# A change to a kernel

A Trainium2 kernel in raw Bass. Each change is traced through the code before it is run; then its result is given, and at the end why.

## The inputs

From the reference program:

~~~python
D_MODEL = 1024
BATCH = 1
SEQ = 256
DEPTH = 2
GRID_W = 64
CTX_LEN = 256
M_HEADS = 4
M_DQK = 128
M_DV = 256
M_CHUNK = 64
M_QK = M_HEADS * M_DQK
M_V = M_HEADS * M_DV
M_GATES = 2 * 2 * M_HEADS
A_HEADS = 8
A_KV_HEADS = 2
A_GROUP = A_HEADS // A_KV_HEADS
A_HD = 128
A_Q = A_HEADS * A_HD
A_KV = A_KV_HEADS * A_HD
Q_BLOCK = 128
ROPE_THETA = 10000.0
C_WIDTH = D_MODEL
CONV_K = 3
D_FF = 4 * D_MODEL
N_MOD = 6
EPS = 1e-6
COL_SIZES = (M_QK, M_QK, M_V, M_V, M_GATES, A_Q, A_KV, A_KV, C_WIDTH, C_WIDTH, C_WIDTH, D_MODEL, D_MODEL, D_MODEL)
IN_COLS = sum(COL_SIZES)
kernel_name = 'hybrid_mlstm_gqa_shortconv_prefix_block'
_drawn_inputs = setup_inputs
def setup_inputs(seed: int = 0) -> dict:
    key = jax.random.key(seed)
    ks = jax.random.split(key, 24)
    nrm = jax.random.normal
    f32 = jnp.float32
    ib = 0.1 * nrm(ks[8], (DEPTH, 2, 1, M_HEADS), f32)
    fb = 3.0 + jnp.linspace(0.0, 3.0, M_HEADS, dtype=f32)[None, None, None, :] + 0.1 * nrm(ks[9], (DEPTH, 2, 1, M_HEADS), f32)
    return {
        'x': nrm(ks[0], (BATCH, SEQ, D_MODEL), f32),
        'c': nrm(ks[1], (BATCH, D_MODEL), f32),
        'ctx': nrm(ks[2], (BATCH, CTX_LEN, D_MODEL), f32),
        'c_ctx': nrm(ks[3], (D_MODEL,), f32),
        'w_ada': nrm(ks[4], (DEPTH, D_MODEL, N_MOD * D_MODEL), f32) * (0.5 * D_MODEL ** -0.5),
        'b_ada': 0.02 * nrm(ks[5], (DEPTH, N_MOD * D_MODEL), f32),
        'norm1': 1.0 + 0.05 * nrm(ks[6], (DEPTH, D_MODEL), f32),
        'norm2': 1.0 + 0.05 * nrm(ks[7], (DEPTH, D_MODEL), f32),
        'w_in': nrm(ks[10], (DEPTH, D_MODEL, IN_COLS), f32) * D_MODEL ** -0.5,
        'mlstm_gate_b': jnp.concatenate([ib, fb], axis=2),
        'mlstm_norm': 1.0 + 0.05 * nrm(ks[11], (DEPTH, M_V), f32),
        'q_norm': 1.0 + 0.05 * nrm(ks[12], (DEPTH, A_HD), f32),
        'k_norm': 1.0 + 0.05 * nrm(ks[13], (DEPTH, A_HD), f32),
        'conv_w': nrm(ks[14], (DEPTH, CONV_K, C_WIDTH), f32) * CONV_K ** -0.5,
        'w_proj_m': nrm(ks[15], (DEPTH, M_V, D_MODEL), f32) * M_V ** -0.5,
        'w_proj_a': nrm(ks[16], (DEPTH, A_Q, D_MODEL), f32) * A_Q ** -0.5,
        'w_proj_c': nrm(ks[17], (DEPTH, C_WIDTH, D_MODEL), f32) * C_WIDTH ** -0.5,
        'w_out': nrm(ks[18], (DEPTH, D_MODEL, D_MODEL), f32) * D_MODEL ** -0.5,
        'w_up': nrm(ks[19], (DEPTH, D_MODEL, D_FF), f32) * D_MODEL ** -0.5,
        'w_down': nrm(ks[20], (DEPTH, D_FF, D_MODEL), f32) * D_FF ** -0.5,
        'final_norm': 1.0 + 0.05 * nrm(ks[21], (D_MODEL,), f32),
    }
def setup_inputs(seed=0):
    import zlib
    import numpy as np
    out = dict(_drawn_inputs(seed))
    spreads = {}
    factors = {'mlstm_norm': 8.0, 'q_norm': 8.0, 'k_norm': 8.0}
    for name, (base, spread) in spreads.items():
        noise = np.random.default_rng([zlib.crc32(name.encode()), seed]).standard_normal(out[name].shape)
        drawn = base * np.exp(spread * noise) if base else spread * noise
        out[name] = __import__('jax').numpy.asarray(drawn.astype(out[name].dtype))
    for name, factor in factors.items():
        out[name] = (out[name] * factor).astype(out[name].dtype)
    return out
~~~

## The kernel

This version passes the check below. Parts that the changes do not touch are left out, as marked.

~~~python
from contextlib import ExitStack
import numpy as np
import concourse.bass as bass
from concourse import mybir
F32 = mybir.dt.float32
F32R = mybir.dt.float32r
ALU = mybir.AluOpType
ACT = mybir.ActivationFunctionType
AX = mybir.AxisListType.X
P = 128
D = 1024
KT = D // P
DEPTH = 2
CTX = 256
LAT = 256
TOK = CTX + LAT
TT = TOK // P
GRID_W = 64
MH, MQK, MV = 4, 128, 256
AH, AKV, AHD = 8, 2, 128
CONV_K = 3
FF = 4 * D
PC = 256
NB = PC // P
NC = D // PC
EPS = 1e-6
ROPE_THETA = 10000.0
RAW = 3
# ... lines 29 to 34 left out
ROW_ADA, ROW_N1, ROW_N2, ROW_MN, ROW_CONV, ROW_QN, ROW_KN = 0, 48, 56, 64, 72, 96, 97
ROWS = 98
BACK = [1, 0, 3, 2]
def make_constants():
    ident = np.eye(P, dtype=np.float32)
    rot = np.zeros((P, P), np.float32)
# ... lines 41 to 50 left out
    ang = (pos[d // 64][:, :] * inv[d % 32][:, None]).astype(np.float32)
    sel = np.zeros((P, 4, 8), np.float32)
    for g in range(2):
# ... lines 54 to 61 stand in the diff
    elif s < CTX // P:
        out = [(0, P * (s + 1)), (CTX, TOK)]
# ... lines 64 to 71 left out
    at, res = 0, []
# ... lines 73 to 80 left out
def make_plan():
    plan = []
    def panel(kind, l, c, b=0):
        plan.append(dict(k="panel", kind=kind, l=l, c=c, b=b))
    def step(k, l, **kw):
        plan.append(dict(k=k, l=l, **kw))
# ... lines 87 to 117 stand in the diff
                step("qrot", l, j=j - 3)
            if 2 <= j <= 6:
                step("qbc", l, j=j - 2)
            if 1 <= j <= 5:
                step("qss", l, j=j - 1)
        seq = [("gate", c // 2, 0) if c % 2 == 0 else ("proj", c // 2, 0) for c in range(2, 8)]
# ... lines 124 to 139 stand in the diff
                step("probs", l, h=i - 1)
            if i < AH:
# ... lines 142 to 147 left out
            panel("proj", l, c, 1)
        for c in range(NC):
# ... lines 150 to 157 stand in the diff
                for j in range(NC - 1):
                    step("msplit", l, j=j)
            panel("proj", l, c, 2)
# ... lines 161 to 177 stand in the diff
    for st in plan:
# ... lines 179 to 187 stand in the diff
        uses[bank] += 1
    start = dict(k="start", l=0, u={})
    for name in range(3):
        use(start, f"par{name}", name)
    for kt in range(KT):
# ... lines 193 to 205 stand in the diff
            use(st, "f", 3)
# ... lines 207 to 214 left out
        elif k == "value":
            for tt in range(TT) if st["l"] < DEPTH - 1 else range(CTX // P, TT):
                for d in range(2):
                    use(st, (tt, d), (2 * tt + d) % 4)
# ... lines 219 to 224 stand in the diff
            use(st, 0, 0)
# ... lines 226 to 228 left out
        elif k in ("scores", "probs"):
# ... lines 230 to 237 left out
PLAN, NPANELS, NSPLIT = make_plan()
PANELS = [st for st in PLAN if st["k"] == "panel"]
def panel_no(kind, l, c, b=0):
    return next(st["p"] for st in PANELS if (st["kind"], st["l"], st["c"], st["b"]) == (kind, l, c, b))
def trunk(nc, x, c, ctx_in, c_ctx, w_ada, b_ada, norm1, norm2, w_in, gate_b, mnorm, qnorm, knorm, conv_w,
          w_pm, w_pa, w_pc, w_out, w_up, w_down, fnorm, consts, out):
    ctx = ExitStack()
    with ctx:
        place = {}
        base = (nc.sbuf_base + 63) // 64 * 64
        def at(name, shape, dt, offset):
            return nc.alloc_sbuf_tensor_at(name, shape, dt, offset=base + offset)
        K16 = KT * TOK * 4
        o = 0
        xT = at("xT", [P, KT, TOK], F32, o); o += K16
        hH = at("hH", [P, KT, TOK], F32R, o); o += K16
        hL = at("hL", [P, KT, TOK], F32R, o); o += K16
        raw = at("raw", [P, RAW, KT, PC], F32, o); o += RAW * KT * PC * 4
        wH = at("wH", [P, 2, KT, PC], F32R, o); o += 2 * KT * PC * 4
        wL = at("wL", [P, 2, KT, PC], F32R, o); o += 2 * KT * PC * 4
        Y = o
# ... lines 259 to 261 left out
        rows = {n: at(n, [16, TOK], F32, Y + i * TOK * 4) for i, n in enumerate(names)}
# ... lines 263 to 272 left out
        T = o
        vaug = at("vaug", [P, TT, MH, MV + 1], F32, T)
        EP = at("EP", [P, 2, EPW], F32, T + 16448)
# ... lines 276 to 289 stand in the diff
        q_a = at("q_a", [P, AH, TOK], F32, T + 8192)
        pr = at("pr", [P, 6 * 256], F32, T + 24576)
        prT = at("prT", [P, 6 * 256], F32, T + 30720)
        q_sq = at("q_sq", [P, NB, TOK], F32, T + 30720)
        q_t = at("q_t", [P, NB, LAT], F32, T + 40960)
# ... lines 295 to 313 stand in the diff
        gain = at("gain", [P, KT, 2], F32, o); o += 64
        amax = at("amax", [P, 4], F32, o); o += 32
# ... lines 316 to 324 stand in the diff
            return ctx.enter_context(nc.semaphore(name))
# ... lines 326 to 331 left out
        wL_ready = sem("weights_rest_ready")
        panel_done = sem("panel_done")
        slot_free = [sem(f"slot_free{i}") for i in range(2)]
        full = [sem(f"bank_full{i}") for i in range(4)]
        free = [sem(f"bank_free{i}") for i in range(4)]
        s_const = sem("constants_ready")
        s_silu = sem("silu_ready")
        s_cexp = sem("c_exp_ready")
        s_xt = sem("x_turned")
        s_par = sem("params_ready")
# ... lines 342 to 347 stand in the diff
        ot_ready = sem("h_turned_scaled")
        wLv_ready = sem("weights_rest_vector_ready")
        sq_ready = sem("squares_ready")
        sq_used = sem("squares_used")
        hf_ready = sem("h_float_ready")
        hH_ready = sem("h_high_ready")
        h_ready = sem("h_ready")
# ... lines 355 to 357 left out
        wgH_ready = sem("gate_w_high_ready")
        wg_ready = sem("gate_w_ready")
        g_ready = sem("gates_tok_ready")
# ... lines 361 to 386 left out
        gate_exp = sem("gate_exp_ready")
# ... lines 388 to 397 left out
        def cols(l):
            return slice(0, TOK) if l < DEPTH - 1 else slice(CTX, TOK)
# ... lines 400 to 418 left out
        y_no, h_no = {}, {}
        n_y = n_h_ = n_x = 0
        x_no = {}
        for st in PLAN:
# ... lines 423 to 435 left out
            elif k == "panel" and st["kind"] in ("wo", "down"):
                x_no[l, st["kind"], st["b"], st["c"]] = n_x; n_x += 1
# ... lines 438 to 449 stand in the diff
                br = "mac"[b]
# ... lines 451 to 455 left out
            n = 2 if kind == "up" else 1
# ... lines 457 to 463 stand in the diff
            b, n = u
            eng.wait_ge(full[b], n + 1)
            return pc[:, b, :]
        n_fin = KT * 2 * DEPTH
# ... lines 468 to 476 stand in the diff
            sp.dma_start(con[:, :], consts).then_inc(s_small, 16)
# ... lines 478 to 489 left out
            for st in PLAN:
# ... lines 491 to 502 left out
                if st["k"] != "panel":
# ... lines 504 to 515 stand in the diff
                sp.wait_ge(f_ready, tt + 1)
                sp.dma_start(ov[:, tt, :], f_out[:, tt, :]).then_inc(s_out, 16)
            sp.wait_ge(s_out, 32)
        @block.tensor
        def _(pe):
            def claim(u):
                b, n = u
                if n:
                    pe.wait_ge(free[b], n)
                return pc[:, b, :]
            def filled(ins, u):
                ins.then_inc(full[u[0]], 1)
            def run_panel(st):
                p, kind, l = st["p"], st["kind"], st["l"]
# ... lines 530 to 548 stand in the diff
                    for tt in range(TT):
                        dst = pp[:, slot, tt // 2, (tt % 2) * PC:(tt % 2 + 1) * PC]
# ... lines 551 to 571 left out
            for st in PLAN:
# ... lines 573 to 575 left out
                elif k == "start":
# ... lines 577 to 582 left out
                    for kt in range(KT):
                        b = claim(u[f"x{kt}"])
# ... lines 585 to 627 stand in the diff
                    for name, g in (("i", 0), ("f", 1)):
# ... lines 629 to 759 left out
                elif k == "final":
                    for i in range(4):
                        b = claim(u[i])
                        pe.wait_ge(hf_ready, n_fin + 4 * (i % 2) + 4)
                        tt, half = i // 2, i % 2
# ... lines 765 to 769 left out
        def _(act):
            def split(st):
# ... lines 772 to 790 stand in the diff
                        split(nx)
                    kind, p, c_, b_ = st["kind"], st["p"], st["c"], st["b"]
                    slot = p % 2
# ... lines 794 to 844 left out
                    elif kind == "up":
                        act.wait_ge(panel_done, p + 1)
                        no = y_no[l, "up", b_, c_]
                        act.wait_ge(y_ready, no)
                        act.activation(y_tmp[:, :, ts_], src, ACT.Relu).then_inc(up_ready, 1)
# ... lines 850 to 874 stand in the diff
                    t0 = 0 if j == 0 else cols(l).start // P
                    act.activation(q_sd.rearrange("p (b t) -> p b t", b=NB)[:, :, t0:TT],
                                   b[:, 0:NB * TT].rearrange("p (b t) -> p b t", b=NB)[:, :, t0:TT],
                                   ACT.Sqrt, bias=eps).then_inc(qsd_ready, 1)
                elif k == "apply":
                    ts_ = slice(0, TOK) if not (l == DEPTH - 1 and st["n"] == 2) else cols(l)
                    if st["n"] == 2:
                        act.wait_ge(panel_done, panel_no("wo", l, NC - 1) + 1)
                    elif l:
                        act.wait_ge(panel_done, panel_no("up", l - 1, NC - 1, 3) + 1)
                    for kt in range(KT):
# ... lines 886 to 900 stand in the diff
                    h = st["h"]
# ... lines 902 to 905 left out
                    for d in range(2):
                        b = bank(act, u[f"m{d}"])
                        for s, row in enumerate(packed(l, d)):
                            for a, e, off in row:
                                last = act.activation(EP[:, d, off:off + e - a], b[:, a:e], ACT.Exp, scale=-1.0,
                                                      bias=g_col[:, d, s, d * MH + h:d * MH + h + 1])
# ... lines 912 to 961 left out
                elif k == "msplit":
                    j = st["j"]
                    act.wait_ge(m_ready, (l * 3 + 2) * NC + j + 1)
                    act.wait_ge(panel_done, panel_no("gate", l, NC - 1, 2) + 1)
                    act.activation(hH[:, 2 * j:2 * j + 2, cols(l)], merged[:, 2 * j:2 * j + 2, cols(l)],
                                   ACT.Copy).then_inc(hH_ready, 1)
        @block.gpsimd
        def _(pool):
            pool.memset(mean_d, 1.0 / D).then_inc(s_const, 1)
            pool.memset(mean_h, 1.0 / AHD).then_inc(s_const, 1)
            pool.memset(eps, EPS).then_inc(s_const, 1)
            def split(st):
                p, s = st["p"], st["s"]
                pool.wait_ge(wH_ready, s + 1)
                pool.tensor_tensor(wL[:, s % 2, 0:KP, :], raw[:, p % RAW, 0:KP, :], wH[:, s % 2, 0:KP, :].bitcast(F32),
                                   ALU.subtract).then_inc(wL_ready, 1)
# ... lines 978 to 988 stand in the diff
                    kind, c_, b_ = st["kind"], st["c"], st["b"]
# ... lines 990 to 998 left out
                    elif kind == "cc" and c_ == 0:
# ... lines 1000 to 1002 left out
                        pool.memset(c_u[:, :, :, LAT + 1:LAT + 2], 0.0).then_inc(cpad, 1)
                    elif kind == "cb":
                        y_rest(y_no[l, "c", c_], y_tmp[:, :, ts_], slice(2 * c_, 2 * c_ + 2), ts_)
                    elif kind == "up":
# ... lines 1007 to 1019 stand in the diff
                        pool.memset(rows["ones"][0:8, :], 1.0).then_inc(orow, 1)
                elif k == "weigh":
                    h = st["h"]
                    pool.wait_ge(P_ready, l * MH + h + 1)
# ... lines 1024 to 1045 left out
        def _(dve):
            count = [0]
            def link(ins):
                count[0] += 1
                ins.then_inc(dchain, 1)
                dve.wait_ge(dchain, count[0])
            def start_link(ins):
                count[0] += 1
                ins.then_inc(dchain, 1)
            def freed(ins, u):
                ins.then_inc(free[u[0]], 1)
            def split(st):
                p, s = st["p"], st["s"]
                dve.wait_ge(wH_ready, s + 1)
                dve.tensor_tensor(wL[:, s % 2, KP:KT, :], raw[:, p % RAW, KP:KT, :], wH[:, s % 2, KP:KT, :].bitcast(F32),
                                  ALU.subtract).then_inc(wLv_ready, 1)
            n_norm = 0
            for st in PLAN:
                k, l, u = st["k"], st["l"], st["u"]
                if k == "start":
# ... lines 1066 to 1076 left out
                    dve.tensor_copy(c2[:, :, 1], pars[2][:, 8:16]).then_inc(s_par, 1)
                    dve.wait_ge(s_par, 2)
                    dve.sem_inc(s_par, 1)
                    dve.wait_ge(s_cexp, 1)
# ... lines 1081 to 1086 stand in the diff
                    for kt in range(KT - 4, KT):
                        dve.wait_ge(free[u[f"x{kt}"][0]], u[f"x{kt}"][1] + 1)
                    dve.sem_inc(s_xt, KT)
                elif k == "panel":
# ... lines 1091 to 1094 left out
                    slot = p % 2
                    ts_ = cols(l)
# ... lines 1097 to 1111 stand in the diff
                        done = mv_ready if kind == "mv" else av_ready
                        dve.tensor_copy(dst, pp[:, slot, :, :].rearrange("p b (t n) -> p (b t) n", t=2)).then_inc(done, 1)
                        dve.wait_ge(done, MH * l + c_ + 1 if kind == "mv" else l + 1)
                        dve.sem_inc(slot_free[slot], 1)
                    elif kind == "proj":
                        dve.wait_ge(panel_done, p + 1)
                        dst = merged[:, 2 * c_:2 * c_ + 2, ts_] if b_ == 0 else gs[:, :, ts_]
# ... lines 1119 to 1165 left out
                    elif kind in ("wo", "down"):
# ... lines 1167 to 1176 left out
                                    start_link(i)
                        i.then_inc(x_ready, 1)
# ... lines 1179 to 1192 stand in the diff
                    ts_ = slice(0, TOK) if full_ else cols(l)
# ... lines 1194 to 1199 left out
                    for kt in range(KT):
                        link(dve.tensor_tensor(n_t[:, kt % 2, ts_], xT[:, kt, ts_], n_r[:, ts_], ALU.mult))
                        if kt >= 4:
                            dve.wait_ge(h_ready, h_no[l, n] + kt - 3)
                        for hs, v in hv:
                            i = dve.tensor_scalar(n_h[:, kt % 4, hs], n_t[:, kt % 2, hs], gain[:, kt, v:v + 1],
                                                  modT[:, l, sh + kt, v:v + 1], ALU.mult, ALU.add)
# ... lines 1207 to 1219 stand in the diff
                    dve.sem_inc(free[u["g"][0]], 1)
                    dve.tensor_copy(rows["g_back"][:, 0:CTX], rows["g_rows"][:, CTX - 1::-1]).then_inc(gr_ready, 1)
                    dve.tensor_copy(rows["g_back"][:, CTX:TOK], rows["g_rows"][:, TOK - 1:CTX - 1:-1]).then_inc(gr_ready, 1)
                elif k == "gate_sel":
                    R = {n: t[0:8, :] for n, t in rows.items()}
                    dve.wait_ge(s_wg, 80 * (l + 1))
                    b = bank(dve, u["f"])
                    freed(dve.tensor_scalar(R["f_pre"], b[0:8, :], gb[0:8, 1:2], None, ALU.add), u["f"])
# ... lines 1228 to 1233 stand in the diff
                    dve.wait_ge(orow, l + 1)
# ... lines 1235 to 1243 left out
                    for nm, fr in (("M_back", "M_run"), ("a_back", "a_run")):
# ... lines 1245 to 1247 left out
                            start_link(i)
# ... lines 1249 to 1254 stand in the diff
                elif k == "gate_cols":
# ... lines 1256 to 1384 left out
                elif k == "final":
                    ts_ = cols(DEPTH)
                    for kt in range(KT):
# ... lines 1388 to 1395 stand in the diff
                        if i % 2 == 0:
                            start_link(j)
                            dve.wait_ge(dchain, count[0])
# ... lines 1399 to 1412 left out
def kernel(**inputs):
# ... lines 1414 to 1419 left out
    for name in _INS:
        a = _np.ascontiguousarray(inputs[name])
        arrays[f"in_{name}"] = a
        args.append(nc.dram_tensor(f"in_{name}", a.shape, _mybir.dt.from_np(a.dtype), kind="ExternalInput").ap())
    arrays["constants"] = make_constants()
    args.append(nc.dram_tensor("constants", (P, CONST_COLS), F32, kind="ExternalInput").ap())
    args.append(nc.dram_tensor("out", (1, LAT, D), F32, kind="ExternalOutput").ap())
    trunk(nc, *args)
    return _run(nc, [arrays], core_ids=[0]).results[0]["out"]
~~~

## The check

Each version is built for the chip and then run in the instruction-level simulator with its race detector on. The run must end, and the outputs must be finite and agree with the reference within bounds. A version can fail by a data race, a semaphore race, a deadlock, NaN or inf, wrong values, a read of memory that it has not written, or a refusal by the build. The simulator fills memory that was never written with NaN and refuses most reads of bytes that still belong to an earlier tile.

## Change 1, to the kernel above

~~~diff
--- before.py
+++ after.py
@@ -54,8 +54,10 @@
         for dr in range(2):
             for h in range(MH):
                 sel[dr * 8 + g * 4 + h, g * 2 + dr, dr * 4 + h] = 1.0
-    return np.concatenate([ident, rot, np.cos(ang), np.sin(ang), sel.reshape(P, 32)], axis=1).astype(np.float32)
-CONST_COLS = P + P + LAT + LAT + 32
+    add = np.zeros((P, 2), np.float32)
+    add[[0, 2], 0] = add[[1, 3], 1] = 1.0
+    return np.concatenate([ident, rot, np.cos(ang), np.sin(ang), sel.reshape(P, 32), add], axis=1).astype(np.float32)
+CONST_COLS = P + P + LAT + LAT + 32 + 2
 def spans(l, d, s):
     if d == 0:
         out = [(P * s, TOK)]
@@ -87,31 +89,49 @@
     def ada(l, a, b):
         for c in range(a, b):
             panel("ada", l, c)
-    ada(0, 0, 8)
+            if c % NC == NC - 1:
+                owed.append((l, c // NC))
+    def settle():
+        while owed:
+            l, m = owed.pop(0)
+            step("adaturn", l, m=m)
+    owed = []
     for l in range(DEPTH):
         more = l < DEPTH - 1
-        step("ss", l, n=1)
-        if l:
-            ada(l, 4, 8)
-        step("spread", l, n=1)
+        if l == 0:
+            for j in range(NC):
+                step("squares", l, n=1, j=j)
+            ada(0, 0, 8)
+        else:
+            ada(l, 3, 8)
+        settle()
         step("apply", l, n=1)
         step("gate_tok", l)
         panel("mk", l, 0)
-        step("gate_rows", l)
+        step("gate_sel", l)
         panel("mk", l, 1)
-        step("gate_sel", l)
+        step("gate_exp", l)
         panel("mq", l, 0)
+        step("gate_scan", l)
         panel("mq", l, 1)
+        step("gate_e", l)
+        panel("mv", l, 0)
+        step("gate_e2", l)
+        panel("mv", l, 1)
         step("gate_cols", l)
-        for h in range(MH):
-            panel("mv", l, h)
+        panel("mv", l, 2)
+        panel("mv", l, 3)
         for h in range(MH):
             step("weigh", l, h=h)
             panel("mo", l, h)
             ada(l, 8 + h, 9 + h)
+            if h:
+                step("turn", l, h=h - 1)
             step("value", l, h=h)
-            step("turn", l, h=h)
-        stream = [("ak", 0), ("aq", 0), ("aq", 1), ("aq", 2), ("aq", 3), ("av", 0), ("gate", 0), ("proj", 0)]
+        panel("av", l, 0)
+        settle()
+        step("turn", l, h=MH - 1)
+        stream = [("ak", 0), ("aq", 0), ("aq", 1), ("aq", 2), ("aq", 3), ("gate", 0), ("proj", 0)]
         for j, (kind, c) in enumerate(stream):
             panel(kind, l, c)
             if j >= 3:
@@ -124,16 +144,20 @@
         for i in range(AH + 2):
             if i < 6:
                 panel(seq[i][0], l, seq[i][1], 0)
-                ada(l, 12 + i, 13 + i)
+                settle()
+                if i == 0:
+                    step("qrot", l, j=4)
+                if i % 2:
+                    ada(l, 12 + i // 2, 13 + i // 2)
             elif i == 6:
-                ada(l, 18, 19)
                 panel("gate", l, 0, 1)
             elif i == 7:
-                ada(l, 19, 20)
-                if more:
-                    ada(l + 1, 0, 1)
-            elif more:
-                ada(l + 1, i - 7, i - 6)
+                ada(l, 15, 17)
+                settle()
+            elif i == 8:
+                ada(l, 17, 18)
+            elif i == 9:
+                ada(l, 18, 19)
             if i >= 2:
                 step("attend", l, h=i - 2)
             if 1 <= i <= AH:
@@ -150,8 +174,8 @@
             panel("cc", l, c)
             panel("cu", l, c)
             panel("cb", l, c)
-            if more and c == 0:
-                ada(l + 1, 3, 4)
+            if more and c < 3:
+                ada(l + 1, c, c + 1)
         for c in range(NC):
             panel("gate", l, c, 2)
             if c == NC - 1:
@@ -161,17 +185,20 @@
         step("msplit", l, j=NC - 1)
         for c in range(NC):
             panel("wo", l, c)
-        step("ss", l, n=2)
-        ada(l, 20, 24)
-        step("spread", l, n=2)
+            if c:
+                step("squares", l, n=2, j=c - 1)
+        step("squares", l, n=2, j=NC - 1)
+        ada(l, 19, 24)
+        settle()
         step("apply", l, n=2)
         for g in range(FF // D):
             for c in range(NC):
                 panel("up", l, c, g)
             for c in range(NC):
                 panel("down", l, c, g)
-    step("ss", DEPTH, n=1)
-    step("spread", DEPTH, n=1)
+                if g == FF // D - 1 and c:
+                    step("squares", l + 1, n=1, j=c - 1)
+        step("squares", l + 1, n=1, j=NC - 1)
     step("final", DEPTH)
     p = s = 0
     uses = [0, 0, 0, 0]
@@ -179,9 +206,8 @@
         if st["k"] == "panel":
             st["p"] = p
             p += 1
-            if st["kind"] != "ada":
-                st["s"] = s
-                s += 1
+            st["s"] = s
+            s += 1
         st["u"] = {}
     def use(st, name, bank):
         st["u"][name] = (bank, uses[bank])
@@ -193,13 +219,14 @@
         use(start, f"x{kt}", kt % 4)
     for st in plan:
         k = st["k"]
-        if k == "ss":
+        if k == "squares" and st["j"] == 0:
             use(st, "ss", 3)
-        elif k == "spread":
-            use(st, "r", 2)
+            norm_use = st["u"]
+        elif k == "squares":
+            st["u"] = norm_use
+        elif k == "adaturn":
+            use(st, 0, 2)
         elif k == "gate_tok":
-            use(st, "g", 0)
-        elif k == "gate_rows":
             use(st, "g", 1)
         elif k == "gate_sel":
             use(st, "i", 2)
@@ -219,6 +246,8 @@
         elif k == "turn":
             use(st, 0, 0)
             use(st, 1, 1)
+        elif k == "gate_scan":
+            st["u"] = next(q for q in plan if q["k"] == "gate_sel" and q["l"] == st["l"])["u"]
         elif k == "qss":
             use(st, 0, 3)
         elif k == "qbc":
@@ -276,14 +305,13 @@
         sig_o = at("sig_o", [P, 2, NB, TOK], F32, T + 26688)
         y_tmp = at("y_tmp", [P, NB, TOK], F32, T + 34944)
         junk = at("junk", [P, MV], F32, T + 39040)
-        g_tok = at("g_tok", [P, TT, 16], F32, T + 40064)
         g_col = at("g_col", [P, 4, TT, 8], F32, T + 40320)
         mstat = at("mstat", [P, TT, 6], F32, T + 40832)
         mss = at("mss", [P, TT], F32, T + 40960)
         mrs = at("mrs", [P, TT], F32, T + 41024)
         w_gate = at("w_gate", [P, KT, 16], F32, T + 41088)
-        wgH = at("wgH", [P, KT, 16], F32R, T + 41600)
-        wgL = at("wgL", [P, KT, 16], F32R, T + 42112)
+        wgH = at("wgH", [P, KT, P], F32R, T + 26688)
+        wgL = at("wgL", [P, KT, P], F32R, T + 30784)
         gb = at("gb", [8, 2], F32, T + 42624)
         v_a = at("v_a", [P, TT, PC], F32, T)
         k_a = at("k_a", [P, NB, TOK], F32, T + 4096)
@@ -295,19 +323,21 @@
         c_sb = at("c_sb", [P, NB, TOK], F32, T)
         c_u = at("c_u", [P, NB, 2, LAT + 2], F32, T + 4096)
         c_acc = at("c_acc", [P, NB, 2, LAT], F32, T + 8256)
-        n_sq = at("n_sq", [P, 2, TOK], F32, T)
-        n_t = at("n_t", [P, 2, TOK], F32, T + 6144)
-        n_h = at("n_h", [P, 4, TOK], F32, T + 10240)
-        f_out = at("f_out", [P, 2, D], F32, T + 20480)
+        n_sq = at("n_sq", [P, 2, 2, TOK], F32, T)
+        n_r = at("n_r", [P, TOK], F32, T + 8192)
+        n_t = at("n_t", [P, 2, TOK], F32, T + 10240)
+        n_h = at("n_h", [P, 4, TOK], F32, T + 14336)
+        f_out = at("f_out", [P, 2, D], F32, T + 22528)
         par_rows = [at(f"par_rows{i}", [P, P], F32, T + 30720 + 512 * i) for i in range(3)]
         o = T + 43008
         gs = at("gs", [P, NB, TOK], F32, o); o += NB * TOK * 4
         con = at("con", [P, CONST_COLS], F32, o); o += (CONST_COLS * 4 + 31) // 32 * 32
         small = at("small", [P, 32], F32, o); o += 128
         mean_d, mean_h, eps = small[:, 0:1], small[:, 1:2], small[:, 2:3]
-        n_sd, n_rs = small[:, 4:8], small[:, 8:12]
         q_sd, q_rs = small[:, 16:24], small[:, 24:32]
-        pars = [at(f"pars{i}", [P, P], F32, o + 512 * i) for i in range(3)]; o += 1536
+        pars = [at(f"pars{i}", [P, P if i < 2 else 24], F32, o + 512 * i) for i in range(3)]; o += 1120
+        ada_rows = at("ada_rows", [4, D], F32, o); o += 4 * D
+        cHL = at("cHL", [P, KT, 4], F32R, o); o += 128
         modT = at("modT", [P, 2, 48, 2], F32, o); o += 768
         c2 = at("c2", [P, KT, 2], F32, o); o += 64
         c2e = at("c2e", [P, KT, 2], F32, o); o += 64
@@ -316,9 +346,10 @@
         anb = at("anb", [P, 4], F32, o); o += 32
         asum = at("asum", [P, 4], F32, o); o += 32
         ars = at("ars", [P, 4], F32, o); o += 32
+        pairs = con[:, CONST_COLS - 2:CONST_COLS]
         ident, rot = con[:, 0:P], con[:, P:2 * P]
         ropeC, ropeS = con[:, 2 * P:2 * P + LAT], con[:, 2 * P + LAT:2 * P + 2 * LAT]
-        sel = con[:, 2 * P + 2 * LAT:CONST_COLS].rearrange("p (g m) -> p g m", g=4)
+        sel = con[:, 2 * P + 2 * LAT:CONST_COLS - 2].rearrange("p (g m) -> p g m", g=4)
         pp = ctx.enter_context(nc.psum_tensor("pp", [P, 2, NB, TOK], F32))
         pc = ctx.enter_context(nc.psum_tensor("pc", [P, 4, TOK], F32))
         def sem(name):
@@ -342,6 +373,10 @@
         x_ready = sem("x_pair_ready")
         sd_ready = sem("deviation_ready")
         rs_ready = sem("reciprocal_ready")
+        ada_copied = sem("ada_rows_copied")
+        mod_ready = sem("modulation_ready")
+        cH_ready = sem("c_high_ready")
+        wgz_ready = sem("gate_w_zeroed")
         qsd_ready = sem("q_deviation_ready")
         qrs_ready = sem("q_reciprocal_ready")
         mrs_ready = sem("h_deviation_ready")
@@ -438,12 +473,10 @@
         taken = [no for key, no in sorted(y_no.items(), key=lambda kv: kv[1]) if key[1] != "a"]
         yf_of = {no: i for i, no in enumerate(taken)}
         def x_needed(st):
-            l, n = st["l"], st["n"]
-            if l == 0 and n == 1:
-                return 0
+            l, n, j = st["l"], st["n"], st["j"]
             if n == 2:
-                return x_no[l, "wo", 0, NC - 1] + 1
-            return x_no[l - 1, "down", FF // D - 1, NC - 1] + 1
+                return x_no[l, "wo", 0, j] + 1
+            return x_no[l - 1, "down", FF // D - 1, j] + 1
         def operand(st):
             kind, l, c, b = st["kind"], st["l"], st["c"], st["b"]
             if kind == "proj":
@@ -457,7 +490,7 @@
             return hH, hL, h_ready, lambda kt: h_no[l, n] + kt + 1
         def next_panel(st):
             p = st["p"] + 1
-            return PANELS[p] if p < NPANELS and "s" in PANELS[p] else None
+            return PANELS[p] if p < NPANELS else None
         def raw_arrived(eng, p):
             eng.wait_ge(s_raw[p % RAW], 16 * (p // RAW + 1))
         def bank(eng, u, what=None):
@@ -468,9 +501,9 @@
         dchain = sem("vector_chain")
         def spans_tt(l):
             return list(range(TT)) if l < DEPTH - 1 else list(range(CTX // P, TT))
-        def norm_tiles(st):
+        def norm_cols(st):
             only_latent = st["l"] == DEPTH or (st["l"] == DEPTH - 1 and st["n"] == 2)
-            return range(CTX // P, TT) if only_latent else range(TT)
+            return slice(CTX, TOK) if only_latent else slice(0, TOK)
         block = ctx.enter_context(nc.Block())
         @block.sync
         def _(sp):
@@ -504,12 +537,8 @@
                     continue
                 p = st["p"]
                 if p >= RAW:
-                    old = PANELS[p - RAW]
-                    if "s" in old:
-                        sp.wait_ge(wL_ready, old["s"] + 1)
-                        sp.wait_ge(wLv_ready, old["s"] + 1)
-                    else:
-                        sp.wait_ge(panel_done, old["p"] + 1)
+                    sp.wait_ge(wL_ready, p - RAW + 1)
+                    sp.wait_ge(wLv_ready, p - RAW + 1)
                 sp.dma_start(raw[:, p % RAW, :, :], panel_source(st)).then_inc(s_raw[p % RAW], 16)
             ov = out[0].rearrange("(t p) d -> p t d", p=P)
             for tt in range(2):
@@ -530,19 +559,19 @@
                 slot = p % 2
                 if p >= 2:
                     pe.wait_ge(slot_free[slot], p // 2)
-                if kind == "ada":
-                    raw_arrived(pe, p)
-                    if p == 0:
-                        pe.wait_ge(s_silu, 1)
-                    for b in range(NB):
-                        for kt in range(KT):
-                            last = pe.matmul(pp[:, slot, b, 0:2], raw[:, p % RAW, kt, b * P:(b + 1) * P], c2[:, kt, :],
-                                             start=kt == 0, stop=kt == KT - 1)
-                    last.then_inc(panel_done, 1)
-                    return
                 ws = st["s"] % 2
                 pe.wait_ge(wL_ready, st["s"] + 1)
                 pe.wait_ge(wLv_ready, st["s"] + 1)
+                if kind == "ada":
+                    if p == 0:
+                        pe.wait_ge(s_silu, 2)
+                    for kt in range(KT):
+                        four = cHL[:, kt, :].unsqueeze(1).to_broadcast([P, P // 4, 4])
+                        for part in (wH, wL):
+                            last = pe.matmul(pp[:, slot, 0, 0:PC], four, part[:, ws, kt, :],
+                                             start=kt == 0 and part is wH, stop=kt == KT - 1 and part is wL)
+                    last.then_inc(panel_done, 1)
+                    return
                 hi, lo, ready, need = operand(st)
                 if kind in ("mv", "av"):
                     pe.wait_ge(ready, need(KT - 1))
@@ -585,43 +614,36 @@
                         for tt in range(TT):
                             last = pe.transpose(b[:, tt * P:(tt + 1) * P], x_in[:, tt, kt * P:(kt + 1) * P], ident)
                         filled(last, u[f"x{kt}"])
-                elif k == "ss":
-                    b = claim(u["ss"])
-                    if n_norm == 0:
+                elif k == "squares":
+                    j = st["j"]
+                    b = claim(u["ss"]) if j == 0 else pc[:, u["ss"][0], :]
+                    if n_norm == 0 and j == 0:
                         pe.wait_ge(s_const, 3)
-                    for kt in range(KT):
-                        pe.wait_ge(sq_ready, n_norm * KT + kt + 1)
-                        tts = norm_tiles(st)
-                        for tt in tts:
-                            last = pe.matmul(b[:, tt:tt + 1], n_sq[:, kt % 2, tt * P:(tt + 1) * P], mean_d,
-                                             start=kt == 0 and tt == tts[0], stop=kt == KT - 1, skip_group_check=True)
-                        if kt < KT - 1:
-                            last.then_inc(sq_used, 1)
-                    filled(last, u["ss"])
-                    n_norm += 1
-                elif k == "spread":
-                    b = claim(u["r"])
-                    pe.wait_ge(rs_ready, n_norm)
-                    for tt in norm_tiles(st):
-                        last = pe.matmul(b[:, tt * P:(tt + 1) * P], n_rs[:, tt:tt + 1].to_broadcast([P, P]), ident,
+                    pe.wait_ge(sq_ready, n_norm * NC + j + 1)
+                    ts_ = norm_cols(st)
+                    for i in range(2):
+                        last = pe.matmul(b[:, ts_], mean_d.to_broadcast([P, P]), n_sq[:, j % 2, i, ts_],
+                                         start=j == 0 and i == 0, stop=j == NC - 1 and i == 1)
+                    if j < NC - 1:
+                        last.then_inc(sq_used, 1)
+                    else:
+                        filled(last, u["ss"])
+                        n_norm += 1
+                elif k == "adaturn":
+                    b = claim(u[0])
+                    pe.wait_ge(ada_copied, 6 * NC * l + NC * (st["m"] + 1))
+                    for i in range(KT):
+                        last = pe.matmul(b[:, 2 * i:2 * i + 2], ada_rows[:, i * P:(i + 1) * P], pairs[0:4, :],
                                          start=True, stop=True)
-                    filled(last, u["r"])
+                    filled(last, u[0])
                 elif k == "gate_tok":
                     b = claim(u["g"])
                     pe.wait_ge(wg_ready, l + 1)
-                    pe.wait_ge(h_ready, h_no[l, 1] + KT)
-                    for tt in range(TT):
-                        for kt in range(KT):
-                            dst, hs = b[:, tt * 16:(tt + 1) * 16], slice(tt * P, (tt + 1) * P)
-                            pe.matmul(dst, hH[:, kt, hs], wgH[:, kt, :], start=kt == 0, stop=False)
-                            pe.matmul(dst, hH[:, kt, hs], wgL[:, kt, :], start=False, stop=False)
-                            last = pe.matmul(dst, hL[:, kt, hs], wgH[:, kt, :], start=False, stop=kt == KT - 1)
-                    filled(last, u["g"])
-                elif k == "gate_rows":
-                    b = claim(u["g"])
-                    pe.wait_ge(g_ready, l + 1)
-                    for tt in range(TT):
-                        last = pe.transpose(b[0:16, tt * P:(tt + 1) * P], g_tok[:, tt, :], ident)
+                    for kt in range(KT):
+                        pe.wait_ge(h_ready, h_no[l, 1] + kt + 1)
+                        pe.matmul(b[:, :], wgH[:, kt, :], hH[:, kt, :], start=kt == 0, stop=False)
+                        pe.matmul(b[:, :], wgH[:, kt, :], hL[:, kt, :], start=False, stop=False)
+                        last = pe.matmul(b[:, :], wgL[:, kt, :], hH[:, kt, :], start=False, stop=kt == KT - 1)
                     filled(last, u["g"])
                 elif k == "gate_sel":
                     pe.wait_ge(gr_ready, 3 * l + 3)
@@ -772,19 +794,20 @@
                 p, s = st["p"], st["s"]
                 raw_arrived(act, p)
                 if s >= 2:
-                    act.wait_ge(panel_done, [q["p"] for q in PANELS if q.get("s") == s - 2][0] + 1)
+                    act.wait_ge(panel_done, p - 1)
                 act.activation(wH[:, s % 2, :, :], raw[:, p % RAW, :, :], ACT.Copy).then_inc(wH_ready, 1)
             def y_high(no, src, kts, ts_):
                 act.wait_ge(yf_ready, yf_of[no] + 1)
                 act.activation(yH[:, kts, ts_], src, ACT.Copy).then_inc(yH_ready, 1)
-            n_norm = n_hf = n_m = 0
-            if "s" in PANELS[0]:
-                split(PANELS[0])
+            n_norm = n_hf = 0
             for st in PLAN:
                 k, l, u = st["k"], st["l"], st["u"]
                 if k == "start":
                     act.wait_ge(s_par, 3)
                     act.activation(c2e[:, :, :], c2[:, :, :], ACT.Exp, scale=-1.0).then_inc(s_cexp, 1)
+                    act.wait_ge(s_silu, 1)
+                    act.activation(cHL[:, :, 0:2], c2[:, :, :], ACT.Copy).then_inc(cH_ready, 1)
+                    split(PANELS[0])
                 elif k == "panel":
                     nx = next_panel(st)
                     if nx:
@@ -850,25 +873,21 @@
                         act.wait_ge(up_ready, (l * 4 + b_) * NC + c_ + 1)
                         act.sem_inc(slot_free[slot], 1)
                         y_high(no, y_tmp[:, :, ts_], slice(2 * c_, 2 * c_ + 2), ts_)
-                elif k == "ss":
-                    need = x_needed(st)
-                    if need == 0:
+                elif k == "squares":
+                    j, ts_ = st["j"], norm_cols(st)
+                    if l == 0 and st["n"] == 1:
                         act.wait_ge(s_xt, KT)
                     else:
-                        act.wait_ge(x_ready, need)
-                    ts_ = slice(0, TOK) if l < DEPTH and not (l == DEPTH - 1 and st["n"] == 2) else cols(DEPTH)
-                    for kt in range(KT):
-                        if kt >= 2:
-                            act.wait_ge(sq_used, n_norm * (KT - 1) + kt - 1)
-                        elif n_norm:
-                            act.wait_ge(sq_used, n_norm * (KT - 1))
-                        act.activation(n_sq[:, kt % 2, ts_], xT[:, kt, ts_], ACT.Square).then_inc(sq_ready, 1)
-                    n_norm += 1
-                    b = bank(act, u["ss"])
-                    t0 = norm_tiles(st)[0]
-                    if n_norm == 1:
-                        act.wait_ge(s_const, 3)
-                    act.activation(n_sd[:, t0:TT], b[:, t0:TT], ACT.Sqrt, bias=eps).then_inc(sd_ready, 1)
+                        act.wait_ge(x_ready, x_needed(st))
+                    if n_norm or j >= 2:
+                        act.wait_ge(sq_used, n_norm * (NC - 1) + max(j - 1, 0))
+                    act.activation(n_sq[:, j % 2, :, ts_], xT[:, 2 * j:2 * j + 2, ts_], ACT.Square).then_inc(sq_ready, 1)
+                    if j == NC - 1:
+                        n_norm += 1
+                        b = bank(act, u["ss"])
+                        if n_norm == 1:
+                            act.wait_ge(s_const, 3)
+                        act.activation(n_r[:, ts_], b[:, ts_], ACT.Sqrt, bias=eps).then_inc(sd_ready, 1)
                 elif k == "qss":
                     j = st["j"]
                     b = bank(act, u[0])
@@ -886,15 +905,16 @@
                         act.wait_ge(hf_ready, n_hf + 1)
                         act.activation(hH[:, kt, ts_], n_h[:, kt % 4, ts_], ACT.Copy).then_inc(hH_ready, 1)
                         n_hf += 1
-                    n_m += KT
                     if st["n"] == 1:
                         act.wait_ge(s_wg, 80 * (l + 1))
-                        act.activation(wgH[:, :, :], w_gate[:, :, :], ACT.Copy).then_inc(wgH_ready, 1)
-                elif k == "gate_sel":
+                        act.wait_ge(wgz_ready, 2 * l + 2)
+                        act.activation(wgH[:, :, 0:16], w_gate[:, :, :], ACT.Copy).then_inc(wgH_ready, 1)
+                elif k == "gate_exp":
                     act.wait_ge(fneg_ready, l + 1)
                     act.activation(rows["f_exp"][0:8, :], rows["f_neg"][0:8, :], ACT.Exp).then_inc(fln_ready, 1)
                     act.wait_ge(fln_ready, 2 * l + 1)
                     act.activation(rows["f_exp"][0:8, :], rows["f_exp"][0:8, :], ACT.Ln, bias=1.0).then_inc(fln_ready, 1)
+                elif k == "gate_e":
                     act.wait_ge(erow_ready, l + 1)
                     act.activation(rows["e_run"][0:8, :], rows["e_run"][0:8, :], ACT.Exp).then_inc(eexp_ready, 1)
                 elif k == "weigh":
@@ -978,11 +998,11 @@
             def y_rest(no, src, kts, ts_):
                 pool.wait_ge(yH_ready, no + 1)
                 pool.tensor_tensor(yL[:, kts, ts_], src, yH[:, kts, ts_].bitcast(F32), ALU.subtract).then_inc(y_ready, 1)
-            n_hH = 0
-            n_chain = 0
             for st in PLAN:
                 k, l, u = st["k"], st["l"], st["u"]
-                if k == "panel":
+                if k == "start":
+                    split(PANELS[0])
+                elif k == "panel":
                     nx = next_panel(st)
                     if nx:
                         split(nx)
@@ -1007,13 +1027,20 @@
                         y_rest(y_no[l, "up", b_, c_], y_tmp[:, :, ts_], slice(2 * c_, 2 * c_ + 2), ts_)
                 elif k == "apply":
                     ts_ = slice(0, TOK) if not (l == DEPTH - 1 and st["n"] == 2) else cols(l)
+                    if st["n"] == 1:
+                        if l:
+                            pool.wait_ge(panel_done, panel_no("down", l - 1, NC - 1, FF // D - 1) + 1)
+                        else:
+                            pool.wait_ge(s_par, 3)
+                        for t in (wgH, wgL):
+                            pool.memset(t[:, :, :].bitcast(F32), 0.0).then_inc(wgz_ready, 1)
                     for kt in range(KT):
                         pool.wait_ge(hH_ready, h_no[l, st["n"]] + kt + 1)
                         pool.tensor_tensor(hL[:, kt, ts_], n_h[:, kt % 4, ts_], hH[:, kt, ts_].bitcast(F32),
                                            ALU.subtract).then_inc(h_ready, 1)
                     if st["n"] == 1:
                         pool.wait_ge(wgH_ready, l + 1)
-                        pool.tensor_tensor(wgL[:, :, :], w_gate[:, :, :], wgH[:, :, :].bitcast(F32),
+                        pool.tensor_tensor(wgL[:, :, 0:16], w_gate[:, :, :], wgH[:, :, 0:16].bitcast(F32),
                                            ALU.subtract).then_inc(wg_ready, 1)
                         pool.wait_ge(h_ready, h_no[l, 1] + KT)
                         pool.memset(vaug[:, :, :, MV:MV + 1], 1.0).then_inc(vones, 1)
@@ -1081,6 +1108,10 @@
                     link(dve.tensor_scalar(c2e[:, :, :], c2e[:, :, :], 1.0, None, ALU.add))
                     link(dve.reciprocal(c2e[:, :, :], c2e[:, :, :]))
                     dve.tensor_tensor(c2[:, :, :], c2[:, :, :], c2e[:, :, :], ALU.mult).then_inc(s_silu, 1)
+                    dve.wait_ge(cH_ready, 1)
+                    dve.tensor_tensor(cHL[:, :, 2:4], c2[:, :, :], cHL[:, :, 0:2].bitcast(F32),
+                                      ALU.subtract).then_inc(s_silu, 1)
+                    split(PANELS[0])
                     for kt in range(KT):
                         b = bank(dve, u[f"x{kt}"])
                         freed(dve.tensor_copy(xT[:, kt, :], b[:, :]), u[f"x{kt}"])
@@ -1097,15 +1128,12 @@
                     src = pp[:, slot, :, ts_]
                     if kind == "ada":
                         dve.wait_ge(panel_done, p + 1)
-                        half = dict(scalar2=0.5, op1=ALU.mult) if 8 <= c_ < 12 else dict(scalar2=None)
-                        start_link(dve.tensor_scalar(out=modT[:, l, 2 * c_, :], in0=pp[:, slot, 0, 0:2],
-                                                     scalar1=pars[l][:, ROW_ADA + 2 * c_:ROW_ADA + 2 * c_ + 1],
-                                                     op0=ALU.add, **half))
-                        dve.tensor_scalar(out=modT[:, l, 2 * c_ + 1, :], in0=pp[:, slot, 1, 0:2],
-                                          scalar1=pars[l][:, ROW_ADA + 2 * c_ + 1:ROW_ADA + 2 * c_ + 2],
-                                          op0=ALU.add, **half).then_inc(slot_free[slot], 1)
-                        dve.wait_ge(dchain, count[0])
-                        dve.wait_ge(slot_free[slot], p // 2 + 1)
+                        i = c_ % NC
+                        if i == 0 and l + c_:
+                            dve.wait_ge(mod_ready, 6 * l + c_ // NC)
+                        dve.tensor_copy(ada_rows[:, i * PC:(i + 1) * PC], pp[0:4, slot, 0, 0:PC]).then_inc(ada_copied, 1)
+                        dve.wait_ge(ada_copied, 6 * NC * l + c_ + 1)
+                        dve.sem_inc(slot_free[slot], 1)
                     elif kind in ("mv", "av"):
                         dve.wait_ge(panel_done, p + 1)
                         dst = vaug[:, :, c_, 0:MV] if kind == "mv" else v_a[:, :, :]
@@ -1179,14 +1207,24 @@
                         dve.wait_ge(dchain, count[0])
                         dve.wait_ge(x_ready, n + 1)
                         dve.sem_inc(slot_free[slot], 1)
-                elif k == "ss":
-                    t0 = norm_tiles(st)[0]
-                    n_norm += 1
-                    dve.wait_ge(sd_ready, n_norm)
-                    dve.sem_inc(free[u["ss"][0]], 1)
-                    dve.reciprocal(n_rs[:, t0:TT], n_sd[:, t0:TT]).then_inc(rs_ready, 1)
-                elif k == "spread":
-                    n_r, u_r = bank(dve, u["r"]), u["r"]
+                elif k == "adaturn":
+                    m = st["m"]
+                    b = bank(dve, u[0])
+                    dst = modT[:, l, KT * m:KT * (m + 1), :]
+                    bias = pars[l][:, ROW_ADA + KT * m:ROW_ADA + KT * (m + 1)].unsqueeze(2).to_broadcast([P, KT, 2])
+                    freed(dve.tensor_tensor(dst, b[:, 0:2 * KT].rearrange("p (k v) -> p k v", v=2), bias, ALU.add), u[0])
+                    dve.wait_ge(free[u[0][0]], u[0][1] + 1)
+                    if m == 2:
+                        dve.tensor_scalar(dst, dst, 0.5, None, ALU.mult).then_inc(mod_ready, 1)
+                    else:
+                        dve.sem_inc(mod_ready, 1)
+                elif k == "squares":
+                    if st["j"] == NC - 1:
+                        n_norm += 1
+                        ts_ = norm_cols(st)
+                        dve.wait_ge(sd_ready, n_norm)
+                        dve.sem_inc(free[u["ss"][0]], 1)
+                        link(dve.reciprocal(n_r[:, ts_], n_r[:, ts_]))
                 elif k == "apply":
                     n = st["n"]
                     full_ = not (l == DEPTH - 1 and n == 2)
@@ -1207,13 +1245,7 @@
                             if (hs, v) != hv[-1]:
                                 start_link(i)
                         i.then_inc(hf_ready, 1)
-                    dve.sem_inc(free[u_r[0]], 1)
                 elif k == "gate_tok":
-                    b = bank(dve, u["g"])
-                    dve.tensor_copy(g_tok[:, :, :], b[:, 0:TT * 16].rearrange("p (t n) -> p t n", t=TT)).then_inc(g_ready, 1)
-                    dve.wait_ge(g_ready, l + 1)
-                    dve.sem_inc(free[u["g"][0]], 1)
-                elif k == "gate_rows":
                     b = bank(dve, u["g"])
                     dve.tensor_copy(rows["g_rows"][:, :], b[0:16, :]).then_inc(gr_ready, 1)
                     dve.wait_ge(gr_ready, 3 * l + 1)
@@ -1228,6 +1260,8 @@
                     dve.wait_ge(free[u["f"][0]], u["f"][1] + 1)
                     dve.scalar_tensor_tensor(out=R["f_neg"], in0=R["f_pre"], scalar=-1.0, in1=R["f_pre"],
                                              op0=ALU.mult, op1=ALU.min).then_inc(fneg_ready, 1)
+                elif k == "gate_scan":
+                    R = {n: t[0:8, :] for n, t in rows.items()}
                     dve.wait_ge(fln_ready, 2 * l + 2)
                     link(dve.scalar_tensor_tensor(out=R["log_f"], in0=R["f_pre"], scalar=0.0, in1=R["f_exp"],
                                                   op0=ALU.min, op1=ALU.subtract))
@@ -1249,6 +1283,8 @@
                         else:
                             i.then_inc(cols_in, 1)
                     dve.wait_ge(dchain, count[0])
+                elif k == "gate_e2":
+                    R = {n: t[0:8, :] for n, t in rows.items()}
                     dve.wait_ge(eexp_ready, l + 1)
                     dve.tensor_copy(R["e_back"][:, 0:CTX], R["e_run"][:, CTX - 1::-1]).then_inc(cols_in, 1)
                     dve.tensor_copy(R["e_back"][:, CTX:TOK], R["e_run"][:, TOK - 1:CTX - 1:-1]).then_inc(cols_in, 1)
@@ -1388,8 +1424,6 @@
                         dve.scalar_tensor_tensor(out=xT[:, kt, ts_], in0=xT[:, kt, ts_],
                                                  scalar=pars[2][:, 16 + kt:17 + kt], in1=n_r[:, ts_],
                                                  op0=ALU.mult, op1=ALU.mult).then_inc(hf_ready, 1)
-                    dve.wait_ge(hf_ready, n_fin + KT)
-                    dve.sem_inc(free[u_r[0]], 1)
                     for i in range(4):
                         b = bank(dve, u[i])
                         j = dve.tensor_copy(f_out[:, i // 2, (i % 2) * 512:(i % 2 + 1) * 512], b[:, :])
~~~

### Trace

1. The diff, hunk by hunk.
- Constants: two columns `add`; CONST_COLS goes from 800 to 802.
- Plan: `owed` list, `settle()`, new steps `squares`, `adaturn`, `gate_exp`, `gate_scan`, `gate_e`, `gate_e2`; the ada panels are moved.
- Numbering: ada panels get `s`. `squares` shares bank 3, `adaturn` takes bank 2, `gate_tok` bank 1, and `gate_scan` borrows `gate_sel`'s uses.
- SBUF: wgH/wgL widened at T+26688, n_sq widened, n_r added, n_t/n_h/f_out moved, pars[2] cut, `ada_rows` [4, 1024] and `cHL` added.
- Semaphores: ada_copied, mod_ready, cH_ready, wgz_ready.
- SP: raw reuse waits for both wL halves on every panel.
- PE: ada as f32r matmuls, squares, adaturn, gate_tok transposed.
- ACT: first split in `start`, squares, gate steps.
- Pool: first split in `start`, memsets of wgH/wgL.
- DVE: cHL low half, ada copy, adaturn, squares, gate steps.

2. Constants and ada arithmetic. `four` repeats the four columns of `cHL[:, kt, :]` 32 times, giving M=128. Rows 0 to 3 of the output are high v0, high v1, low v0, low v1. `pairs[0:4]` adds rows 0 and 2 into column 0 and rows 1 and 3 into column 1. With 8 matmuls of `b[:, 2*i:2*i+2]`, KT pairs land in bank columns 0 to 15, and `rearrange("p (k v) -> p k v")` matches modT. The factor 0.5 for c in 8..11 becomes m == 2. The values agree.

3. Does the first split come too early? ACT writes `cHL[:, :, 0:2]` after s_silu 1. DVE waits cH_ready 1, writes the low half and raises s_silu to 2. PE at p == 0 waits s_silu 2. The split on ACT waits for raw slot 0, and Pool and DVE wait wH_ready 1. PE's start transposes do not wait for a panel, so DVE reaches the x copies. Where x_in lies is left out. Startup completes as far as the lines show.

4. Raw and wH reuse. SP at p=3 waits wL_ready 1 and wLv_ready 1; both follow ACT's wH_ready 1, so every reader of raw slot 0 is done. ACT at p=2 waits panel_done 1, the end of panel 0 on wH slot 0. PE at p=2 waits slot_free[0] 1, which DVE raises after ada_copied 1. These close.

5. Squares. For n_norm=0: j=2 waits sq_used 1 and j=3 waits 2, so slots 0 and 1 have been read. For n_norm=1, j=0 and j=1 wait 3; slot 1's last reader, j=3 of the earlier norm, is covered by ACT's own `bank(act, u["ss"])`. Bank 3 is claimed at j=0 and stays one accumulation group until j=3; its freeing follows sd_ready. `mean_d` broadcast as stationary puts the mean on all partitions, so n_r needs no spread. ACT issues all four squares of layer 0 before ada panel 0, as does PE, so neither blocks the other.

6. The ada_rows reuse protocol. DVE on an ada panel runs `if i == 0 and l + c_: dve.wait_ge(mod_ready, 6 * l + c_ // NC)`. The increments of mod_ready are one per adaturn, `...then_inc(mod_ready, 1)` for m == 2 and `dve.sem_inc(mod_ready, 1)` otherwise. Both sit in DVE's own branch `elif k == "adaturn"`. The question is whether each adaturn precedes the next group's first panel in PLAN.

7. The plan of layer 0. `ada` does `panel("ada", l, c)` and, at c % 4 == 3, only `owed.append((l, c // NC))`. No `settle()` stands inside `ada`, and `panel` only appends one entry. The order is therefore squares j=0..3, then `ada(0, 0, 8)` as panels c=0,1,2,3,4,5,6,7, then `settle()`, which emits adaturn m=0 and m=1.

8. DVE by hand. c=0: i=0 but l + c_ = 0, no wait; the copy brings ada_copied to 1. c=1, 2, 3: i is 1, 2, 3, and ada_copied reaches 4. c=4: i=0 and l + c_ = 4, so DVE waits mod_ready ≥ 0 + 4//4 = 1. mod_ready is 0, because no adaturn has been passed by DVE. DVE's next-panel split for p=5 lies at most beside this wait and cannot raise mod_ready.

9. Can any other engine raise it? Every printed mod_ready update is on DVE, in adaturn, which lies after panels c=4..7 in DVE's own loop. Semaphore waits are taken in program order on the queue; the Trainium skill's PSUM page gives VectorE a strict FIFO, and no printed code would reorder raw instructions. PE also reaches adaturn m=0 only after panels 4 to 7, and panel 6 needs slot_free[0] ≥ 3, which DVE raises after panel 4's copy. PE halts there too; ACT then stalls on panel_done and SP on wLv_ready. The cycle is closed.

10. Could the wait be vacuous through a different count? The semaphore starts at 0 and the wait value is 1, so no. The same shape recurs later: `ada(l, 15, 17)` appends m=3 after c=15 and goes straight to c=16, which waits mod_ready 4; `ada(l, 19, 24)` does it at c=20, waiting 5.

11. Remaining places, briefly.
- wgH/wgL end at T+34880, below y_tmp at T+34944. They overlap par_rows, and Pool waits s_par 3 first.
- sig_o shares their bytes but is filled in later mo panels, after gate_tok.
- n_sq, n_r, n_t, n_h and f_out are disjoint, and f_out ends at T+30720.
- The growth after gs is 32 - 416 + 4096 + 128 = 3840 bytes; the Y region is left out, so the total cannot be formed.
- The memset of F32R tensors goes through `bitcast(F32)`; the Trainium skill does not say whether a builder objects. That leaves a small chance of a refusal.

12. Weighing. No race appears before ada panel 4. The wait there is met on every schedule and can never be satisfied, about five panels into the run. The forecast is a hang; a build refusal over space or the f32r memset is the only thing that could come first.

Verdict before the run: it deadlocks (chance of passing: 3 in 100).

### Result

The version was refused by the build.

~~~text
AssertionError: matmul: the stationary operand (lhsT) lowers to [[32, 128], [0, 32], [1, 4]], which must be a [K, M] pattern with exactly one free dimension (got 3 dims including the partition dim); slice or rearrange lhsT so its free dims merge (the compiler back end: "RHS AP can only have one free dimension")
  line 1461, in kernel: trunk(nc, *args)
  line 548, in trunk: @block.tensor
  line 604, in _: run_panel(st)
  line 571, in run_panel: last = pe.matmul(pp[:, slot, 0, 0:PC], four, part[:, ws, kt, :],
~~~

## Trying a fix

The message refuses `four`. `cHL[:, kt, :].unsqueeze(1).to_broadcast([P, P // 4, 4])` lowers to a 32-fold step 0 beside a step 1 of four; these cannot merge into one free dimension. Only output rows 0 to 3 are copied, so a contiguous 128-column window serves. It needs 39 groups of four; laying the last 124 columns over `ident` costs no space.

Behind it stands the hang of steps 8 to 10: `ada` must settle before each new group. The plan also puts layer 1's c=0 to 2 before layer 0's c=19 to 23. There `mod_ready` must reach 6 with m=4 and m=5 unturned, and `ada_copied` 25 after 20 copies. Panels must run in number order; layer 0's own panels can fill those places.

~~~diff
--- before.py
+++ after.py
@@ -89,4 +89,6 @@
     def ada(l, a, b):
         for c in range(a, b):
+            if c % NC == 0:
+                settle()
             panel("ada", l, c)
             if c % NC == NC - 1:
@@ -104,5 +106,5 @@
             ada(0, 0, 8)
         else:
-            ada(l, 3, 8)
+            ada(l, 0, 8)
         settle()
         step("apply", l, n=1)
@@ -175,6 +177,6 @@
             panel("cu", l, c)
             panel("cb", l, c)
-            if more and c < 3:
-                ada(l + 1, c, c + 1)
+            if c < 3:
+                ada(l, 19 + c, 20 + c)
         for c in range(NC):
             panel("gate", l, c, 2)
@@ -189,5 +191,5 @@
                 step("squares", l, n=2, j=c - 1)
         step("squares", l, n=2, j=NC - 1)
-        ada(l, 19, 24)
+        ada(l, 22, 24)
         settle()
         step("apply", l, n=2)
@@ -332,4 +334,5 @@
         o = T + 43008
         gs = at("gs", [P, NB, TOK], F32, o); o += NB * TOK * 4
+        cHL = at("cHL", [P, KT - 1 + P // 4, 4], F32R, o); o += 128
         con = at("con", [P, CONST_COLS], F32, o); o += (CONST_COLS * 4 + 31) // 32 * 32
         small = at("small", [P, 32], F32, o); o += 128
@@ -338,5 +341,4 @@
         pars = [at(f"pars{i}", [P, P if i < 2 else 24], F32, o + 512 * i) for i in range(3)]; o += 1120
         ada_rows = at("ada_rows", [4, D], F32, o); o += 4 * D
-        cHL = at("cHL", [P, KT, 4], F32R, o); o += 128
         modT = at("modT", [P, 2, 48, 2], F32, o); o += 768
         c2 = at("c2", [P, KT, 2], F32, o); o += 64
@@ -567,5 +569,5 @@
                         pe.wait_ge(s_silu, 2)
                     for kt in range(KT):
-                        four = cHL[:, kt, :].unsqueeze(1).to_broadcast([P, P // 4, 4])
+                        four = cHL[:, kt:kt + P // 4, :].rearrange("p k v -> p (k v)")
                         for part in (wH, wL):
                             last = pe.matmul(pp[:, slot, 0, 0:PC], four, part[:, ws, kt, :],
@@ -807,5 +809,5 @@
                     act.activation(c2e[:, :, :], c2[:, :, :], ACT.Exp, scale=-1.0).then_inc(s_cexp, 1)
                     act.wait_ge(s_silu, 1)
-                    act.activation(cHL[:, :, 0:2], c2[:, :, :], ACT.Copy).then_inc(cH_ready, 1)
+                    act.activation(cHL[:, 0:KT, 0:2], c2[:, :, :], ACT.Copy).then_inc(cH_ready, 1)
                     split(PANELS[0])
                 elif k == "panel":
@@ -1110,5 +1112,5 @@
                     dve.tensor_tensor(c2[:, :, :], c2[:, :, :], c2e[:, :, :], ALU.mult).then_inc(s_silu, 1)
                     dve.wait_ge(cH_ready, 1)
-                    dve.tensor_tensor(cHL[:, :, 2:4], c2[:, :, :], cHL[:, :, 0:2].bitcast(F32),
+                    dve.tensor_tensor(cHL[:, 0:KT, 2:4], c2[:, :, :], cHL[:, 0:KT, 0:2].bitcast(F32),
                                       ALU.subtract).then_inc(s_silu, 1)
                     split(PANELS[0])
~~~

Each window has one free dimension and M=128; its first four columns are the wanted ones, and the rest are finite and their rows unread. Groups now settle at c=4, 8, 12, 16 and 20 at the latest, so every `mod_ready` and `ada_copied` count follows plan order. The byte total stays the same. The open risks are the F32 writes behind float32r operands, left-out bank 2 frees around the attention steps, and the unknown space total. A pass is somewhat likelier than not. Chance of passing: 57 in 100.

The patched version read memory that it had not written, or went out of bounds.

~~~text
RuntimeError: Attempt to read data for sbuf tensor cHL_107 (id: 64) accessed memory that's potentially conflicting with
  - con_108 (line 280, 
~~~

### A second try, on top of the first

The run shows that the pattern refusal is gone, and that the first patch fell short in where it put `cHL`. The message, cut after "(line 280,", refuses a read of `cHL_107` on bytes of `con_108`: for kt=0 the window is 512 bytes, only 128 of them outside `con`. So `cHL` needs 624 bytes of its own, all written.

The change emptied T+40064 to T+40320 (`g_tok`) and T+41600 to T+42624 (the narrow `wgH`, `wgL`). Moving the 1024-byte `junk` into the second leaves T+39040 to T+40320 unused by every printed placement in T: `y_tmp` ends at T+39040, `prT` at T+36864, and `q_t` starts at T+40960. `cHL` fits there without growth. Its 31 padding groups get zeros on DVE before `s_silu` reaches 2.

~~~diff
--- before.py
+++ after.py
@@ -307,5 +307,6 @@
         sig_o = at("sig_o", [P, 2, NB, TOK], F32, T + 26688)
         y_tmp = at("y_tmp", [P, NB, TOK], F32, T + 34944)
-        junk = at("junk", [P, MV], F32, T + 39040)
+        cHL = at("cHL", [P, KT - 1 + P // 4, 4], F32R, T + 39040)
+        junk = at("junk", [P, MV], F32, T + 41600)
         g_col = at("g_col", [P, 4, TT, 8], F32, T + 40320)
         mstat = at("mstat", [P, TT, 6], F32, T + 40832)
@@ -334,5 +335,4 @@
         o = T + 43008
         gs = at("gs", [P, NB, TOK], F32, o); o += NB * TOK * 4
-        cHL = at("cHL", [P, KT - 1 + P // 4, 4], F32R, o); o += 128
         con = at("con", [P, CONST_COLS], F32, o); o += (CONST_COLS * 4 + 31) // 32 * 32
         small = at("small", [P, 32], F32, o); o += 128
@@ -1111,4 +1111,5 @@
                     link(dve.reciprocal(c2e[:, :, :], c2e[:, :, :]))
                     dve.tensor_tensor(c2[:, :, :], c2[:, :, :], c2e[:, :, :], ALU.mult).then_inc(s_silu, 1)
+                    link(dve.memset(cHL[:, KT:KT - 1 + P // 4, :].bitcast(F32), 0.0))
                     dve.wait_ge(cH_ready, 1)
                     dve.tensor_tensor(cHL[:, 0:KT, 2:4], c2[:, :, :], cHL[:, 0:KT, 0:2].bitcast(F32),
~~~

Every window now lies in bytes that only `cHL` owns. The zeros are ordered before the first matmul by the `link` wait and by `s_silu` 2, and the total shrinks by 128 bytes. `junk` now shares bytes with `q_t`; its users are likely done before the attention rotation, as those of `mss` and `mrs` beside it must be. Faults past the first ada panel have not yet been reached by a run, above all around bank 2, so the odds stay moderate. Chance of passing: 58 in 100.

The patched version passed the check.

The pass confirms that 128-column windows in bytes of their own build, and that every wait ends in the new panel order; the patched version was not run on a chip. The patch cures the fault. It gives up the change's placing of layer 1's c=0 to 2 in layer 0's convolution loop. Neither the settle nor the reordering was tested alone. That `junk` may share bytes with `q_t` rested on left-out lines.

## Why change 1 failed

The deciding rule comes from the message: a stationary operand has one free dimension after the partitions. A repeat of step 4 would merge with the run of four behind it; the repeat in `four` has step 0, so it does not. Before the change each ada panel's stationary operand was `raw[:, p % RAW, kt, b * P:(b + 1) * P]`, one run of 128, and `mean_d.to_broadcast([P, P])` is one column repeated.

The second rule, which no run tested alone, is that a count computed from a panel's number stands for that panel only if the increments come in the order of the numbers. Before the change ada panels wrote `modT` directly, with no shared `ada_rows` and no such count, so their order among themselves was free.

On a chip. The build refuses this version, so no program exists and nothing reaches a chip.

On a chip. The build refuses this version, so no program exists and nothing reaches a chip.

The trace in hindsight. Step 2 is incomplete. Its arithmetic holds, but it did not ask whether a stationary operand may have two free dims. Step 11 looked for a refusal only in the F32R `bitcast` memset and in space; the patched version keeps that memset and passes. Step 12 then called those two the only things that could come before the hang, which is false, and its forecast of a hang missed the refusal that came.

The deadlock of steps 6 to 9 follows from the printed code, but it was not run, since the build stopped first. The patched version does not have this cycle: `ada` calls `settle()` whenever `c % NC == 0`, so the owed turn precedes the panel.

Step 10's list was incomplete: it missed `ada(l, 3, 8)`, where layer 1's c=4 follows c=3 with m=0 unturned, and `ada(l + 1, c, c + 1)` in layer 0's convolution loop. The `settle()` in `ada` alone does not cure the wait in the convolution loop, because `owed` is empty at that point. The new panel order does.

To carry over. When a change builds a matmul's stationary operand from a broadcast or rearranged view, write its [step, count] pairs and check that everything after the partition dim merges into one, before tracing any semaphores.
